# A change to a kernel

A Trainium2 kernel in raw Bass. Each change is traced through the code before it is run; then its result is given, and at the end why.

## The inputs

From the reference program:

~~~python
D_MODEL = 1024
BATCH = 1
SEQ = 128
DEPTH = 2
DEC_BATCH = 1
DEC_SEQ = 1024
PAST_LEN = 128
GRID_W = 64
N_HEADS = 8
N_KV_HEADS = 2
HEAD_DIM = 64
ATTN_WIDTH = N_HEADS * HEAD_DIM
KV_WIDTH = N_KV_HEADS * HEAD_DIM
POOL_WIDTH = D_MODEL - ATTN_WIDTH
POOL_WINDOWS = (2, 4, 8, 16)
N_POOL_GROUPS = len(POOL_WINDOWS)
POOL_GROUP = POOL_WIDTH // N_POOL_GROUPS
FOURIER_WIDTH = D_MODEL // 4
N_FOURIER_GROUPS = 4
FOURIER_GROUP = FOURIER_WIDTH // N_FOURIER_GROUPS
CONV_WIDTH = D_MODEL - FOURIER_WIDTH
CONV_K = 3
D_FF = 2816
FFN_CONV_K = 3
ROPE_THETA = 10000.0
Q_BLOCK = 128
LN_EPS = 1e-6
RMS_EPS = 1e-6
N_EVEN = (DEPTH + 1) // 2
N_ODD = DEPTH // 2
N_ATTN_LAYERS = N_EVEN
IN_EVEN = ATTN_WIDTH + 2 * KV_WIDTH + POOL_WIDTH
IN_ODD = 3 * CONV_WIDTH + FOURIER_WIDTH
DEEPNORM_ALPHA = (2 * DEPTH) ** 0.25
DEEPNORM_BETA = (8 * DEPTH) ** -0.25
kernel_name = 'hybrid_diffusion_prefix_trunk_step'
_drawn_inputs = setup_inputs
def setup_inputs(seed: int = 0) -> dict:
    key = jax.random.key(seed)
    ks = iter(jax.random.split(key, 32))
    def nrm(shape, scale):
        return jax.random.normal(next(ks), shape, jnp.float32) * scale
    D = D_MODEL
    return {
        'x_prompt': nrm((BATCH, SEQ, D), 1.0),
        'x_sample': nrm((DEC_BATCH, DEC_SEQ, D), 1.0),
        'cache_k': nrm((DEC_BATCH, N_ATTN_LAYERS, PAST_LEN, N_KV_HEADS, HEAD_DIM), 1.0),
        'cache_v': nrm((DEC_BATCH, N_ATTN_LAYERS, PAST_LEN, N_KV_HEADS, HEAD_DIM), 1.0),
        'c': nrm((DEC_BATCH, D), 1.0),
        'c_ctx': nrm((D,), 1.0),
        'w_ada': nrm((DEPTH, D, 6 * D), D ** -0.5),
        'b_ada': nrm((DEPTH, 6 * D), 0.02),
        'w_in_even': nrm((N_EVEN, D, IN_EVEN), D ** -0.5),
        'q_norm_g': 1.0 + nrm((N_EVEN, HEAD_DIM), 0.02),
        'k_norm_g': 1.0 + nrm((N_EVEN, HEAD_DIM), 0.02),
        'w_pool': nrm((N_EVEN, N_POOL_GROUPS, POOL_GROUP, POOL_GROUP), POOL_GROUP ** -0.5),
        'pool_scale': 1.0 + nrm((N_EVEN, POOL_WIDTH), 0.02),
        'w_in_odd': nrm((N_ODD, D, IN_ODD), D ** -0.5),
        'conv_w': nrm((N_ODD, CONV_K, CONV_WIDTH), CONV_K ** -0.5),
        'conv_b': nrm((N_ODD, CONV_WIDTH), 0.02),
        'w_out': nrm((DEPTH, D, D), D ** -0.5 * DEEPNORM_BETA),
        'w_up': nrm((DEPTH, D, 2 * D_FF), D ** -0.5),
        'ffn_conv_w': nrm((DEPTH, FFN_CONV_K, D_FF), FFN_CONV_K ** -0.5),
        'ffn_conv_b': nrm((DEPTH, D_FF), 0.02),
        'w_down': nrm((DEPTH, D_FF, D), D_FF ** -0.5 * DEEPNORM_BETA),
        'ln_g': 1.0 + nrm((DEPTH, 2, D), 0.02),
        'ln_b': nrm((DEPTH, 2, D), 0.02),
    }
def setup_inputs(seed=0):
    import zlib
    import numpy as np
    out = dict(_drawn_inputs(seed))
    spreads = {}
    factors = {'cache_k': 8.0,
     'cache_v': 8.0,
     'q_norm_g': 8.0,
     'pool_scale': 25.532,
     'conv_b': 8.0,
     'ffn_conv_b': 8.0}
    for name, (base, spread) in spreads.items():
        noise = np.random.default_rng([zlib.crc32(name.encode()), seed]).standard_normal(out[name].shape)
        drawn = base * np.exp(spread * noise) if base else spread * noise
        out[name] = __import__('jax').numpy.asarray(drawn.astype(out[name].dtype))
    for name, factor in factors.items():
        out[name] = (out[name] * factor).astype(out[name].dtype)
    return out
~~~

## The kernel

This version passes the check below. Parts that the changes do not touch are left out, as marked.

~~~python
from contextlib import ExitStack
import numpy as np
import concourse.bass as bass
from concourse import mybir
F32 = mybir.dt.float32
F32R = mybir.dt.float32r
ALU = mybir.AluOpType
ACT = mybir.ActivationFunctionType
AX_X = mybir.AxisListType.X
P = 128
D = 1024
KD = D // P
# ... lines 13 to 16 left out
CH = 384
NCH = TOK // CH
HD, NH, NKV = 64, 8, 2
G = NH // NKV
AW = NH * HD
QK = AW + NKV * HD
# ... lines 23 to 25 left out
CW = 768
CB = CW // P
FW = D - CW
FB = FW // P
DFF = 2816
NF = DFF // P
NG = NF // 2
ALPHA = 4.0 ** 0.25
EPS = 1e-6
PADW = TOK + 4
PIECES = [[(0, CTX, 1), (CTX, CH - CTX, CTX + 2)]] + [[(c * CH, CH, c * CH + 2)] for c in range(1, NCH)]
PPW = TOK + 24
PPIECES = [[(0, CTX, 8), (CTX, CH - CTX, CTX + 16)]] + [[(c * CH, CH, c * CH + 16)] for c in range(1, NCH)]
# ... lines 39 to 55 stand in the diff
        return 0, m
    if m < 10:
        return 1, m - 6
    return (0, m - 4) if m < 16 else (1, m - 12)
# ... lines 60 to 63 left out
C_ID, C_EDGE, C_SELC, C_SELB, C_EPS, NCON = 0, 128, 192, 194, 450, 452
def constants():
    con = np.zeros((P, NCON), np.float32)
    con[:, C_ID:C_ID + P] = np.eye(P)
    for g, w in enumerate(WINDOWS):
# ... lines 69 to 98 left out
def build(nc, t):
    ctx = ExitStack()
    with ctx:
        base = (nc.sbuf_base + 31) // 32 * 32
        REG = 8 * 2 * TOK * 4
        off_a, off_b = base, base + REG
        off_c = base + 2 * REG
        def at(name, shape, dt, off):
            return nc.alloc_sbuf_tensor_at(name, shape, dt, offset=off)
# ... lines 108 to 122 left out
        conds = fixed("conds", [P, KD, 2])
        fgrp = fixed("fgrp", [P, 4, 2])
        stats = fixed("stats", [P, 3, 48])
        small = fixed("small", [P, 64])
        off_raw_u = end[0]
        raw_u = fixed("raw_u", [P, 2, KD, P])
        raw_d = fixed("raw_d", [P, 2, D])
# ... lines 130 to 133 left out
        ident = con[:, C_ID:C_ID + P]
        eps = con[:, C_EPS:C_EPS + 1]
        ln_y = at("ln_y", [P, 3, D], F32, off_s)
        ln_t = at("ln_t", [P, D], F32, off_s + 12288)
# ... lines 138 to 146 stand in the diff
        k4 = at("k4", [P, NKV, 2, HD], F32, off_s + 22528)
        xn = at("xn", [P, NH + NKV, HD], F32, off_s + 23552)
        rope_a = at("rope_a", [P, NH + NKV, HD], F32, off_s + 26112)
        rope_b = at("rope_b", [P, NH + NKV, HD], F32, off_s + 28672)
        sq = at("sq", [P, NH + NKV, HD], F32, off_s + 31232)
# ... lines 152 to 164 left out
        pt = at("pt", [P, 2, LKB, G, P], F32R, off_a)
# ... lines 166 to 187 left out
        ps = ctx.enter_context(nc.psum_tensor("ps", [P, 8, 512], F32))
        sems = {}
        def sem(name):
            sems[name] = ctx.enter_context(nc.semaphore(name))
            return sems[name]
        s_con = sem("s_con")
        setup_t, setup_c = sem("setup_t"), sem("setup_c")
        u_loaded = [sem(f"u_loaded{i}") for i in range(2)]
        u_hi, u_split, up_done = sem("u_hi"), sem("u_split"), sem("up_done")
# ... lines 197 to 203 stand in the diff
        x_ld = [sem(f"x_ld{i}") for i in range(3)]
        x_st = [sem(f"x_st{i}") for i in range(3)]
        gb_ld, gate_ld, gate_mm, gate_rdy = sem("gb_ld"), sem("gate_ld"), sem("gate_mm"), sem("gate_rdy")
        out_done, out_evac = sem("out_done"), sem("out_evac")
        stat1, sd1, rs1, norm1, x1_rdy = (sem(x) for x in ("stat1", "sd1", "rs1", "norm1", "x1_rdy"))
        stat2, sd2, rs2, z_rdy = (sem(x) for x in ("stat2", "sd2", "rs2", "z_rdy"))
        zt_done, mod_done, act_hi, act_rdy = (sem(x) for x in ("zt_done", "mod_done", "act_hi", "act_rdy"))
        v_step, g_step = sem("v_step"), sem("g_step")
        pp_zero, pool_done = sem("pp_zero"), sem("pool_done")
        g_ld, past_ld = sem("g_ld"), sem("past_ld")
        rope_ld = [sem(f"rope_ld{i}") for i in range(2)]
        qkv_done, qkv_free = sem("qkv_done"), sem("qkv_free")
        sq_done, ss_done, qsd, k_rdy, k_hi, k_lo = (sem(x) for x in ("sq_done", "ss_done", "qsd", "k_rdy", "k_hi", "k_lo"))
        kt_tr, kt_ev, v_hi, v_out, kv_st = (sem(x) for x in ("kt_tr", "kt_ev", "v_hi", "v_out", "kv_st"))
        qs_hi, qs_lo, qt_tr = (sem(x) for x in ("qs_hi", "qs_lo", "qt_tr"))
        s_done, mx_done, exp_done, rinv_done, p_rdy = (sem(x) for x in ("s_done", "mx_done", "exp_done", "rinv_done", "p_rdy"))
        tr_done, th_hi = sem("tr_done"), sem("th_hi")
        t_free = [sem(f"t_free{i}") for i in range(2)]
        pv_done, o_cp, o_sum, m_hi, m_att = (sem(x) for x in ("pv_done", "o_cp", "o_sum", "m_hi", "m_att"))
        ph_hi, ph_lo, mix_done, mix_ev, mix_hi, mix_lo = (sem(x) for x in ("ph_hi", "ph_lo", "mix_done", "mix_ev", "mix_hi", "mix_lo"))
        pads, acc_zero = sem("pads"), sem("acc_zero")
        conv_done, silu_done, h_mul, h_hi, h_rdy = (sem(x) for x in ("conv_done", "silu_done", "h_mul", "h_hi", "h_rdy"))
        down_done, down_added = sem("down_done"), sem("down_added")
        fi_hi, fc_done, fc_hi, fc_lo, pos_hi, pos_lo = (sem(x) for x in (
            "fi_hi", "fc_done", "fc_hi", "fc_lo", "pos_hi", "pos_lo"))
# ... lines 229 to 235 stand in the diff
        w_conv = t["w_in_odd"][0].rearrange("(k p) n -> p k n", p=P)
        def dram_rows(ap, tile):
            return ap[bass.ds(tile * P, P), :]
        def u_source(n, f=None):
            if f is not None:
                l, gate = n
                w, col = t["w_up"][l], gate * DFF + f * P
            elif n < U_FFN0:
                w, col = t["w_in_even"][0], QK + NKV * HD + n * P
            elif n < U_CONV:
                w, col = t["w_in_odd"][0], 3 * CW + (n - U_FOUR) * P
            return w.rearrange("(k p) n -> p k n", p=P)[:, :, bass.ds(col, P)]
# ... lines 248 to 250 left out
        def ada_stored(eng, n):
            for s in range(3):
                eng.wait_ge(ada_st[s], 16 + 16 * len(range(s, n, 3)))
        class Step:
# ... lines 255 to 262 left out
            def live(self, lag):
                return self.i is not None or 0 <= self.base - lag < NT
            def first(self, lag):
                return self.i is None and self.base == lag
        def ln_steps(eng, step, loop=lambda i: None):
# ... lines 268 to 271 left out
                for s in range(3, 6):
                    step(Step(s, i))
            loop(None)
            for s in range(9, 11):
# ... lines 276 to 288 stand in the diff
                self.q, self.last, self.ctx = q, last, q is None
                self.uses = t_uses(self.ctx, last)
                first_latent = len(t_uses(True, False)) + 2
                self.half = 0 if self.ctx else q * (len(t_uses(False, False)) // 2) + first_latent // 2
                self.rounds = 1 if self.ctx else 3
                self.nk = 1 if self.ctx else LKB
                self.head0 = 0 if self.ctx else q * NH + NH
                self.unit0 = 0 if self.ctx else q * 2 + 2
                self.round0 = 0 if self.ctx else q * (3 * NH) + NH
                self.key0 = LAT + PAST if self.ctx else 0
            def loc(self, use):
                if use[0] == "q" and use[1] == 0 and not self.ctx:
                    return use[2] - 2
                return self.uses[use]
            def wait_bank(self, eng, loc):
                eng.wait_ge(t_free[loc % 2], self.half + (loc // 2 + 1))
            def wait_evac(self, eng, loc):
                eng.wait_ge(t_free[loc % 2], self.half + (loc // 2 + 2))
        assert len(t_uses(True, False)) % 2 == 0 and len(t_uses(False, False)) % 2 == 0
# ... lines 308 to 336 stand in the diff
        @block.sync
        def _(sp):
            sp.dma_start(con[:], t["k_con"]).then_inc(s_con, 16)
            sp.dma_start(prow[0:8, 3, :], t["c"].rearrange("a (k p) -> (a k) p", p=P)).then_inc(s_con, 16)
            sp.dma_start(prow[8:16, 3, :], t["c_ctx"].rearrange("(k p) -> k p", p=P)).then_inc(s_con, 16)
            for l in range(2):
                sp.dma_start(prow[0:66, l, :], t["ffn_conv_w"][l].rearrange("j (k p) -> (j k) p", p=P)).then_inc(s_con, 16)
                sp.dma_start(prow[66:88, l, :], t["ffn_conv_b"][l:l + 1].rearrange("a (k p) -> (a k) p", p=P)).then_inc(s_con, 16)
            sp.dma_start(prow[0:18, 2, :], t["conv_w"][0].rearrange("j (k p) -> (j k) p", p=P)).then_inc(s_con, 16)
            sp.dma_start(prow[18:24, 2, :], t["conv_b"].rearrange("a (k p) -> (a k) p", p=P)).then_inc(s_con, 16)
            sp.dma_start(prow[24:28, 2, :], t["pool_scale"].rearrange("a (k p) -> (a k) p", p=P)).then_inc(s_con, 16)
            def d_unit(n, src, width=D):
                sp.wait_ge(d_split, n + 1)
                sp.dma_start(raw_d[:, n % 2, 0:width], src).then_inc(d_loaded[n % 2], 16)
# ... lines 351 to 361 stand in the diff
                    sp.wait_ge(act_rdy, NT if stored == 16 else 3 * NT)
                for n in ns:
                    l, j = n // 4, CHUNKS[n % 4]
                    if n >= 2:
# ... lines 366 to 484 left out
            for e in range(1, 6):
                n = U_CONV + 6 * (CB // 2 - 1) + e
                col = (0, 2 * CW, CW)[e % 3] + (CB - 2 + e // 3) * P
# ... lines 488 to 500 left out
        def _(gp):
# ... lines 502 to 511 left out
            for g, w in enumerate(WINDOWS):
                bufs, i, width, first, last = (pool_t1, pool_t2), 0, 2, 1, PPW
                chain(gp.tensor_tensor(bufs[0][:, 1:PPW], pp[:, g, 0:PPW - 1], pp[:, g, 1:PPW], ALU.add))
                while width < w:
                    h = width // 2
                    cur, nxt = bufs[i % 2], bufs[(i + 1) % 2]
                    first, last = first + h, last - h
                    chain(gp.tensor_tensor(nxt[:, first:last], cur[:, first - h:last - h], cur[:, first + h:last + h], ALU.add))
                    width, i = width * 2, i + 1
                cur, nxt = bufs[i % 2], bufs[(i + 1) % 2]
# ... lines 522 to 525 left out
                for j, (start, n) in enumerate(((8, CTX), (CTX + 16, LAT))):
                    chain(gp.tensor_scalar(nxt[:, start:start + n], cur[:, start:start + n], 1.0 / w, 0.0, ALU.mult, ALU.add))
                    o = gp.tensor_tensor(pp[:, g, start:start + n], nxt[:, start:start + n], pp[:, g, start:start + n], ALU.subtract)
                    if g == NPG - 1 and j == 1:
                        o.then_inc(pool_done, 1)
# ... lines 531 to 538 stand in the diff
                    gp.tensor_tensor(sl, sl, small[:, 16 + h % 4:17 + h % 4].broadcast_to([P, tile.nk * P]), ALU.mult).then_inc(p_rdy, 1)
            att_steps(gp, step, lambda tile: None)
            def ln_affine(kind):
                i1 = LN[kind]["i1"]
# ... lines 543 to 571 left out
        def _(act):
            def copy(o, i):
                return act.activation(o, i, ACT.Copy)
            act.wait_ge(setup_t, 4)
            copy(par[:], ps[:, 0, 0:220]).then_inc(setup_c, 1)
            act.activation(conds[:].rearrange("p k c -> p c k"), ps[:, 0, 204:220].rearrange("p (c k) -> p c k", c=2), ACT.Silu).then_inc(setup_c, 1)
            def d_hi_at(slot, count, dst, width=D):
                act.wait_ge(d_loaded[slot], count * 16)
# ... lines 580 to 588 stand in the diff
                act.dma_start(ada[l, :, bass.ds(col, 512)], ada_row[0:2, m % 3, :]).then_inc(ada_st[m % 3], 16)
            for m in range(4):
                ada_evac(m)
            def ln_act(kind, dest):
# ... lines 593 to 595 left out
                def gate(k):
# ... lines 597 to 599 left out
                    copy(ln_g[:].rearrange("p (a n) -> p a n", a=2), ps[:, 6:8, :]).then_inc(gate_rdy, 1)
# ... lines 601 to 693 left out
            def qs_round(tile, j):
# ... lines 695 to 699 left out
                else:
                    src = q_lat[:, bass.ds(tile.q + j // 2, 1), kv * 256:(kv + 1) * 256].rearrange("p a (h d) -> p (a h) d", h=G)
                copy(qs[:, :, 0, 0, :].bitcast(F32R), src)
                copy(qs[:, :, 0, 1, :].bitcast(F32R), src).then_inc(qs_hi, 1)
            def qt_evac(tile, j):
                act.wait_ge(qt_tr, tile.unit0 + (j + 1))
                for r in range(2):
                    bank = tile.loc(("q", j, r)) % 2
                    copy(qt[:, j % 2, 2 * r:2 * r + 2, :, :].rearrange("p h a t -> p (h a t)"), ps[:, 6 + bank, :]).then_inc(t_free[bank], 1)
            def first(tile):
                if tile.ctx:
                    act.wait_ge(qkv_free, NT)
                qs_round(tile, 0)
# ... lines 713 to 733 stand in the diff
                    nb, nw = (3, CH) if tile.nk > 1 else (1, P)
# ... lines 735 to 744 stand in the diff
                    act.wait_ge(o_sum, tile.unit0 + (j + 1))
                    tile.wait_evac(act, loc)
                    tk = 0 if tile.ctx else tile.q + 1
                    copy(act_b[:, 2 * j:2 * j + 2, 0, bass.ds(tk * P, P)], o_f[:]).then_inc(m_hi, 1)
# ... lines 749 to 751 left out
            for g in range(NPG):
                for start, u0, n in ((8, 0, CTX), (CTX + 16, CTX, LAT)):
                    o = copy(ph[:, g, 0, u0:u0 + n], pp[:, g, start:start + n])
# ... lines 755 to 845 left out
            with act.Fori(0, CB // 2) as i:
                for j in range(2):
# ... lines 848 to 856 left out
                    for c in range(NCH):
                        act.wait_ge(cm_rdy, b * 3 + (c + 4))
                        copy(act_a[:, bass.ds(b, 1), 0, c * CH:(c + 1) * CH].rearrange("p a n -> p (a n)"), c_m[:, c * CH:(c + 1) * CH]).then_inc(cm_hi, 1)
# ... lines 860 to 866 left out
        def _(v):
            class Chain:
                def __init__(self):
                    self.n, self.i, self.per, self.start = 0, None, 0, 0
                def __call__(self, ins):
                    self.n += 1
                    ins.then_inc(v_step, 1)
                    v.wait_ge(v_step, self.n if self.i is None else self.i * self.per + self.n)
# ... lines 875 to 878 left out
                    self.n, self.i = self.start + passes * self.per, None
            chain = Chain()
            def lo(dst, src, hi):
# ... lines 882 to 891 stand in the diff
                lo(uw[:, slot, 1, :, :], raw_u[:, slot, :, :], uw[:, slot, 0, :, :]).then_inc(u_split, 1)
            def cols_of(ns):
                for n in ns:
# ... lines 895 to 969 left out
            def qkv_tile(tile, par2, ctx_tile, half=None):
# ... lines 971 to 1002 left out
                v.tensor_tensor(xk[:], rope_a[:, NH:, :], rope_b[:, NH:, :], ALU.add).then_inc(k_rdy, 1)
# ... lines 1004 to 1011 left out
            def qs_split(tile, j):
                v.wait_ge(qs_hi, tile.unit0 + (j + 1))
                kv = j % 2
                if tile.ctx:
                    src = q_ctx[:, kv * G:(kv + 1) * G, :]
                else:
                    src = q_lat[:, bass.ds(tile.q + j // 2, 1), kv * 256:(kv + 1) * 256].rearrange("p a (h d) -> p (a h) d", h=G)
# ... lines 1019 to 1040 stand in the diff
                        v.tensor_tensor(o_f[HD * odd:HD * odd + HD, :, :],
                                        ps[0:HD, 6 + bank, :].rearrange("p (a h t) -> p a h t", h=2, t=P)[:, :, odd, :],
                                        o_t[0:HD, :, :].rearrange("p (a h) t -> p a h t", h=2)[:, :, odd, :], ALU.add).then_inc(done, 1)
                    v.wait_ge(m_hi, tile.unit0 + (j + 1))
                    tk = 0 if tile.ctx else tile.q + 1
# ... lines 1046 to 1053 stand in the diff
            for g in range(NPG):
                v.wait_ge(ph_hi, g + 1)
                for start, u0, n in ((8, 0, CTX), (CTX + 16, CTX, LAT)):
                    o = lo(ph[:, g, 1, u0:u0 + n], pp[:, g, start:start + n], ph[:, g, 0, u0:u0 + n])
# ... lines 1058 to 1062 left out
            for g in range(NPG):
                wo_lo(0, g, D_OUT0)
                v.wait_ge(mix_hi, g + 1)
                lo(act_b[:, 4 + g, 1, :], mf[:], act_b[:, 4 + g, 0, :]).then_inc(mix_lo, 1)
# ... lines 1067 to 1159 left out
            with v.Fori(0, CB // 2) as i:
                chain.enter(i, 7)
                chain(v.tensor_copy(fgrp[:], taps6[:, :, bass.ds(i * 2, 2)]))
                for j in range(2):
# ... lines 1164 to 1167 left out
                    b0 = 3 * ((3 * j + 1) % 2)
# ... lines 1169 to 1178 left out
                    b0 = 3 * ((3 * j + 2) % 2)
# ... lines 1180 to 1184 left out
                    for c in range(NCH):
                        v.wait_ge(cm_hi, b * 3 + (c + 1))
                        sl = slice(c * CH, (c + 1) * CH)
                        line = "p a n -> p (a n)"
                        lo(act_a[:, bass.ds(b, 1), 1, sl].rearrange(line), c_m[:, sl], act_a[:, bass.ds(b, 1), 0, sl].rearrange(line)).then_inc(cm_lo, 1)
# ... lines 1190 to 1195 left out
        @block.tensor
        def _(pe):
            PASSES = ((0, 0), (0, 1), (1, 0))
            pe.wait_ge(s_con, 16 * 10)
# ... lines 1200 to 1213 stand in the diff
                    if n >= 2:
                        pe.wait_ge(cols_done, n - 1)
                    for k in range(KD):
                        mm = pe.matmul(ps[:, 6 + n % 2, 2 * k:2 * k + 2], bias_row[n % 2][0:3, k * P:(k + 1) * P], con[0:3, C_SELC:C_SELC + 2],
                                       start=True, stop=True)
                    mm.then_inc(brow_mm, 1)
# ... lines 1220 to 1223 left out
            def gate(cond, i1):
                for h in range(2):
                    mm = pe.matmul(ps[:, 6 + h, :], con[0:3, C_SELB + P * cond:C_SELB + P * (cond + 1)], ln_u[0:3, 512 * h:512 * (h + 1)],
                                   start=True, stop=True)
                mm.then_inc(gate_mm, 1)
            def ln_turn(tile, i4):
# ... lines 1230 to 1232 left out
                for k in range(KD):
                    mm = pe.transpose(ps[:, 6 + k // 4, (k % 4) * P:(k % 4 + 1) * P], ln_z[:, k * P:(k + 1) * P], ident)
                mm.then_inc(zt_done, 1)
# ... lines 1236 to 1240 left out
            def ln_mid(l, kind, src):
                i1, i4 = LN[kind]["i1"], LN[kind]["i4"]
                def project(tile):
                    if tile >= 3:
                        pe.wait_ge(out_evac, NT * i1 + tile - 2)
                    for h in range(2):
                        for k in range(KD):
                            for a, w in PASSES:
                                mm = pe.matmul(ps[:, 2 * (tile % 3) + h, :], src[:, k, a, tile * P:(tile + 1) * P], wo[l][:, k, w, 512 * h:512 * (h + 1)],
# ... lines 1250 to 1260 left out
            def chunk(out, u_slot, src, c):
                for k in range(KD):
                    for w, a in PASSES:
                        mm = pe.matmul(out, uw[:, u_slot, w, k, :], src[:, k, a, c * CH:(c + 1) * CH],
# ... lines 1265 to 1287 left out
            def qkv(tile):
# ... lines 1289 to 1291 left out
                for k in range(KD):
                    for a, w in PASSES:
# ... lines 1294 to 1296 left out
                        mm = pe.matmul(ps[:, 2 * par2 + 1, 0:256], x, wkv[:, k, w, :], start=st, stop=sp_)
                mm.then_inc(qkv_done, 1)
            def turn_keys(idx):
# ... lines 1300 to 1302 left out
                for kv in range(NKV):
                    mm = pe.transpose(ps[:, 4 + idx % 2, kv * P:(kv + 1) * P], k4[:, kv, :, :].rearrange("p a d -> p (a d)"), ident)
# ... lines 1305 to 1313 left out
            def turn_queries(tile, j):
                pe.wait_ge(qs_lo, tile.unit0 + (j + 1))
                for r in range(2):
                    loc = tile.loc(("q", j, r))
                    tile.wait_bank(pe, loc)
                    for h in range(2):
                        for a in range(2):
                            mm = pe.transpose(ps[:, 6 + loc % 2, (2 * h + a) * P:(2 * h + a + 1) * P],
                                              qs[:, 2 * r + h, a, :, :].rearrange("p b d -> p (b d)"), ident)
                mm.then_inc(qt_tr, 1)
            def first(tile):
                if tile.ctx:
                    pe.wait_ge(qkv_free, NT)
                    pe.wait_ge(kt_ev, NT + 1)
# ... lines 1328 to 1334 stand in the diff
                    if h % 4 == 0:
                        for r in range(2):
                            tile.wait_evac(pe, tile.loc(("q", j, r)))
                    if tile.ctx:
                        if h >= 2:
                            pe.wait_ge(exp_done, h - 1)
                    else:
                        pe.wait_ge(exp_done, tile.head0 + (h - 1))
                    for c in range(3 if tile.nk > 1 else 1):
                        nw = CH if tile.nk > 1 else P
                        k0 = tile.key0 + c * CH
                        for a in range(2):
                            mm = pe.matmul(ps[:, 3 * (h % 2) + c, 0:nw], qt[:, j % 2, h % 4, a, :], kt[:, j % 2, k0:k0 + nw],
# ... lines 1348 to 1354 stand in the diff
                        tile.wait_bank(pe, loc)
                        for b in range(min(3, tile.nk)):
                            mm = pe.transpose(ps[:, 6 + loc % 2, b * P:(b + 1) * P], prob[:, h % 4, (3 * r + b) * P:(3 * r + b + 1) * P], ident)
                        mm.then_inc(tr_done, 1)
                    if h % 4 == 3:
                        j = h // 4
                        loc = tile.loc(("o", j, 0))
                        tile.wait_bank(pe, loc)
                        tile.wait_evac(pe, loc - 1)
                        for a in range(2):
                            for kb in range(tile.nk):
                                mm = pe.matmul(ps[:, 6 + loc % 2, :], vhl[:, tile.key0 // P + kb, j, :, :].rearrange("p a d -> p (a d)"),
                                               pt[:, a, kb, :, :].rearrange("p h t -> p (h t)"),
                                               start=(a, kb) == (0, 0), stop=(a, kb) == (1, tile.nk - 1))
                        mm.then_inc(pv_done, 1)
            att_steps(pe, step, first)
            pe.wait_ge(d_split, D_WPOOL + 3)
            for g in range(NPG):
# ... lines 1373 to 1375 left out
                for c in range(NCH):
                    for w, a in PASSES:
                        mm = pe.matmul(ps[:, 3 * (g % 2) + c, 0:CH], wp[:, w, g, :], ph[:, g, a, c * CH:(c + 1) * CH],
# ... lines 1379 to 1393 left out
            def ffn(l, u0, d0):
                with pe.Fori(0, NG) as g:
                    up_units(g, l, u0)
                    pe.wait_ge(d_split, g * 2 + (d0 + 4))
                    for j in range(2 * NT):
# ... lines 1399 to 1402 left out
                        for b in range(2):
                            for a, w in PASSES:
                                mm = pe.matmul(ps[:, 6 + h, :], hh[l][:, b, a, tile * P:(tile + 1) * P], dw[:, b, w, 512 * h:512 * (h + 1)],
# ... lines 1406 to 1434 left out
            for tile in range(NT):
                if tile >= 2:
                    pe.wait_ge(fc_lo, tile - 1)
                for b in range(FB):
                    for a, w in PASSES:
                        mm = pe.matmul(ps[:, 6 + tile % 2, 2 * P * b:2 * P * (b + 1)], f_in[:, b, a, tile * P:(tile + 1) * P], chan[:, w, :],
# ... lines 1441 to 1446 left out
            for b in range(FB):
                for s in range(2):
                    for a, w in PASSES:
                        mm = pe.matmul(ps[:, 4 + b, 0:P], f_part(0, a, b, s), dw[:, 0, w, s * P:(s + 1) * P],
                                       start=(s, a, w) == (0, 0, 0), stop=(s, a, w) == (1, 1, 0))
            mm.then_inc(d_used, 1)
            for k in range(16):
                pe.wait_ge(d_split, D_TAB + k + 3)
                for b in range(FB):
                    for h in range(2):
                        for a, w in PASSES:
                            mm = pe.matmul(ps[:, 2 * b + h, :], f_part(1 + k // 2, a, b, k % 2), dw[:, (k + 1) % 2, w, 512 * h:512 * (h + 1)],
# ... lines 1459 to 1493 left out
~~~

## The check

Each version is built for the chip and then run in the instruction-level simulator with its race detector on. The run must end, and the outputs must be finite and agree with the reference within bounds. A version can fail by a data race, a semaphore race, a deadlock, NaN or inf, wrong values, a read of memory that it has not written, or a refusal by the build. The simulator fills memory that was never written with NaN and refuses most reads of bytes that still belong to an earlier tile.

## Change 1, to the kernel above

~~~diff
--- before.py
+++ after.py
@@ -39,17 +39,16 @@
 NKEY = LAT + PAST + CTX
 LKB = (LAT + PAST) // P
 U_POOL, U_FFN0, U_FOUR, U_CONV, U_FFN1 = 0, 4, 4 + 4 * NG, 6 + 4 * NG, 24 + 4 * NG
-D_ADA0 = 0
-D_QKV = D_ADA0 + 4 * 16
+D_QKV = 0
 D_WPOOL = D_QKV + 8
 D_OUT0 = D_WPOOL + 1
 D_DOWN0 = D_OUT0 + 8
-D_ADA1 = D_DOWN0 + NF
-D_CHAN = D_ADA1 + 4 * 8
+D_CHAN = D_DOWN0 + NF
 D_CTAB = D_CHAN + 1
 D_TAB = D_CTAB + 1
 D_OUT1 = D_TAB + 16
 D_DOWN1 = D_OUT1 + 8
+ADA_SLOTS = 6
 CHUNKS = (0, 1, 3, 4)
 def ada_half(m):
     if m < 6:
@@ -138,9 +137,10 @@
         ln_z = at("ln_z", [P, D], F32, off_s + 16384)
         ln_u = at("ln_u", [P, D], F32, off_s + 20480)
         ln_g = at("ln_g", [P, D], F32, off_s + 24576)
+        ada_w = [at(f"ada_w{i}", [P, ADA_SLOTS, 2, 512], F32, o) for i, o in enumerate((off_b, off_a + 45056))]
         ada_row = at("ada_row", [P, 3, 512], F32, off_s + 28672)
         bias_row = [at(f"bias_row{i}", [P, D], F32, off_s + 20480 + 4096 * i) for i in range(2)]
-        prow = at("prow", [P, 4, P], F32, off_b + 16384)
+        prow = at("prow", [P, 4, P], F32, off_a)
         kt = at("kt", [P, NKV, NKEY], F32R, off_s)
         vhl = at("vhl", [P, NKEY // P, NKV, 2, HD], F32R, off_s + 10240)
         q_ctx = at("q_ctx", [P, NH, HD], F32, off_s + 20480)
@@ -197,7 +197,8 @@
         bank_free = [sem(f"bank_free{i}") for i in range(2)]
         d_loaded = [sem(f"d_loaded{i}") for i in range(2)]
         d_hi, d_split, d_used = sem("d_hi"), sem("d_split"), sem("d_used")
-        ada_bank = sem("ada_bank")
+        ada_ld = [sem(f"ada_ld{i}") for i in range(ADA_SLOTS)]
+        ada_used, ada_bank = sem("ada_used"), sem("ada_bank")
         ada_st = [sem(f"ada_st{i}") for i in range(3)]
         brow = [sem(f"brow{i}") for i in range(2)]
         brow_mm, cols_done = sem("brow_mm"), sem("cols_done")
@@ -229,7 +230,7 @@
         ch_rdy, cp_rdy, cm_rdy, cm_hi, cm_lo = (sem(x) for x in ("ch_rdy", "cp_rdy", "cm_rdy", "cm_hi", "cm_lo"))
         g_mul = sem("g_mul")
         CREDITS = [(u_split, 2), (up_done, 6), (bank_free[0], 3), (bank_free[1], 3), (d_split, 2), (d_used, 2),
-                   (ada_bank, 3), (ada_st[0], 16), (ada_st[1], 16), (ada_st[2], 16), (conv_done, 1), (silu_done, 1), (h_mul, 3),
+                   (ada_used, ADA_SLOTS), (ada_bank, 3), (ada_st[0], 16), (ada_st[1], 16), (ada_st[2], 16), (conv_done, 1), (silu_done, 1), (h_mul, 3),
                    (down_added, 2), (cp_rdy, 3), (cm_rdy, 3), (t_free[0], 1), (t_free[1], 1)]
         xs = t["xs"]
         ada = t["ada"]
@@ -276,13 +277,13 @@
                 step(Step(s))
         def t_uses(ctx_tile, last):
             order = [("q", 0, 0), ("q", 0, 1)] if ctx_tile else []
-            for s in range(1, 9):
-                nxt = (s - 1) // 4 + 1
-                if s % 4 == 1 and not (nxt > 1 and (ctx_tile or last)):
+            for h in range(NH):
+                nxt = h // 4 + 1
+                if h % 4 == 0 and not (nxt > 1 and (ctx_tile or last)):
                     order += [("q", nxt, 0), ("q", nxt, 1)]
-                order += [("t", s - 1, r) for r in range(1 if ctx_tile else 3)]
-                if (s - 1) % 4 == 3:
-                    order += [("o", (s - 1) // 4, 0)]
+                order += [("t", h, r) for r in range(1 if ctx_tile else 3)]
+                if h % 4 == 3:
+                    order += [("o", h // 4, 0)]
             return {u: n for n, u in enumerate(order)}
         class QTile:
             def __init__(self, q, last=False):
@@ -308,29 +309,31 @@
         def att_steps(eng, step, first, loop=lambda i: None):
             c = QTile(None)
             first(c)
-            for s in range(-1, 9):
+            for s in range(-1, 10):
                 step(c, s)
             q0 = QTile(0)
             first(q0)
-            for s in (-1, 0):
+            for s in (-1, 0, 1):
                 step(q0, s)
             with eng.Fori(0, NQ - 1) as q:
                 loop(q)
                 tile = QTile(q)
-                for s in range(1, 9):
+                for s in range(2, 10):
                     step(tile, s)
             loop(None)
             tile = QTile(NQ - 1, last=True)
-            for s in range(1, 9):
+            for s in range(2, 10):
                 step(tile, s)
         def has_score(tile, s):
             return s + 1 < NH or not (tile.ctx or tile.last)
+        def has_exp(tile, s):
+            return s >= 0 and (s < NH or not (tile.ctx or tile.last))
         def has_trans(s):
-            return 0 <= s - 1 < NH
+            return 0 <= s - 2 < NH
         def turns_queries(tile, s):
-            return s in (1, 5) and not (s == 5 and (tile.ctx or tile.last))
+            return s in (2, 6) and not (s == 6 and (tile.ctx or tile.last))
         def rounds_queries(tile, s):
-            return s in (0, 4, 8) and not (s > 0 and (tile.ctx or tile.last))
+            return s in (1, 5, 9) and not (s > 1 and (tile.ctx or tile.last))
         def conv_unit(i, e):
             return i * 6 + (U_CONV + e), i * 3 + (U_CONV // 2 + e // 2), e % 2
         block = ctx.enter_context(nc.Block())
@@ -351,11 +354,11 @@
             def ada_units(m, i=None):
                 l, half = ada_half(m)
                 col = half * 512 if i is None else i * 1536 + half * 512
-                n = 4 * m if m < 16 else D_ADA1 + 4 * (m - 16)
                 w = t["w_ada"][l].rearrange("(u kk p) n -> u p kk n", kk=2, p=P)
                 for u in range(4):
-                    sp.wait_ge(d_split, n + u + 1 if i is None else i * 12 + (n + u + 1))
-                    sp.dma_start(raw_d[:, (n + u) % 2, :].rearrange("p (kk n) -> p kk n", kk=2), w[u][:, :, bass.ds(col, 512)]).then_inc(d_loaded[(n + u) % 2], 16)
+                    a = 4 * m + u
+                    sp.wait_ge(ada_used, a + 1 if i is None else i * 12 + (a + 1))
+                    sp.dma_start(ada_w[m >= 16][:, a % ADA_SLOTS, :, :], w[u][:, :, bass.ds(col, 512)]).then_inc(ada_ld[a % ADA_SLOTS], 16)
             def bias_rows(ns, stored):
                 ada_stored(sp, stored)
                 if stored > 4:
@@ -531,8 +534,8 @@
                     else:
                         chain(o)
             def step(tile, s):
-                if has_score(tile, s):
-                    h = s + 1
+                if has_exp(tile, s):
+                    h = s
                     i = tile.head0 + h
                     gp.wait_ge(rinv_done, i + 1)
                     sl = prob[:, h % 4, 0:tile.nk * P]
@@ -580,9 +583,9 @@
                 copy(dst, raw_d[:, slot, 0:width]).then_inc(d_hi, 1)
             def ada_evac(m, i=None):
                 l, half = ada_half(m)
-                used = (4 * m if m < 16 else D_ADA1 + 4 * (m - 16)) + 6
+                used = ADA_SLOTS + 4 * m + 4
                 col = half * 512 if i is None else i * 1536 + half * 512
-                act.wait_ge(d_split, used if i is None else i * 12 + used)
+                act.wait_ge(ada_used, used if i is None else i * 12 + used)
                 act.wait_ge(ada_st[m % 3], 16 * (m // 3 + 1) if i is None else i * 16 + 16 * (m // 3 + 1))
                 copy(ada_row[0:2, m % 3, :], ps[0:2, m % 3, :]).then_inc(ada_bank, 1)
                 act.wait_ge(ada_bank, m + 4 if i is None else i * 3 + (m + 4))
@@ -713,21 +716,22 @@
                 qt_evac(tile, 0)
             def step(tile, s):
                 if turns_queries(tile, s):
-                    qt_evac(tile, (s - 1) // 4 + 1)
-                if has_trans(s):
-                    h = s - 1
-                    nb = min(3, tile.nk)
-                    for r in range(tile.rounds):
-                        bank = tile.loc(("t", h, r)) % 2
-                        act.wait_ge(tr_done, tile.round0 + (tile.rounds * h + r + 1))
-                        copy(pt[:, 0, 3 * r:3 * r + nb, h % 4, :], ps[:, 6 + bank, 0:nb * P].rearrange("p (b t) -> p b t", b=nb)).then_inc(th_hi, 1)
-                if has_score(tile, s):
-                    h = s + 1
+                    qt_evac(tile, (s - 2) // 4 + 1)
+                def round_turned(r):
+                    h, nb = s - 2, min(3, tile.nk)
+                    bank = tile.loc(("t", h, r)) % 2
+                    act.wait_ge(tr_done, tile.round0 + (tile.rounds * h + r + 1))
+                    copy(pt[:, 0, 3 * r:3 * r + nb, h % 4, :], ps[:, 6 + bank, 0:nb * P].rearrange("p (b t) -> p b t", b=nb)).then_inc(th_hi, 1)
+                rounds = range(tile.rounds) if has_trans(s) else ()
+                for r in rounds[:2]:
+                    round_turned(r)
+                if has_exp(tile, s):
+                    h = s
                     act.wait_ge(mx_done, tile.head0 + (h + 1))
                     if tile.ctx:
                         if h >= 4:
                             act.wait_ge(tr_done, h - 3)
-                    elif isinstance(tile.q, int) and h < 4:
+                    elif isinstance(tile.q, int) and tile.q == 0 and h < 4:
                         act.wait_ge(tr_done, NH + h - 3)
                     else:
                         act.wait_ge(tr_done, tile.round0 + 3 * (h - 3))
@@ -735,10 +739,12 @@
                     b0 = 3 * (h % 2)
                     act.activation(prob[:, h % 4, 0:nb * nw].rearrange("p (b n) -> p b n", b=nb), ps[:, b0:b0 + nb, 0:nw],
                                    ACT.Exp, bias=small[:, h % 4:h % 4 + 1], scale=1.0, accum_out=small[:, 8 + h % 4:9 + h % 4]).then_inc(exp_done, 1)
+                for r in rounds[2:]:
+                    round_turned(r)
                 if rounds_queries(tile, s):
                     qs_round(tile, s // 4 + 1)
-                if has_trans(s) and (s - 1) % 4 == 3:
-                    j = (s - 1) // 4
+                if has_trans(s) and (s - 2) % 4 == 3:
+                    j = (s - 2) // 4
                     loc = tile.loc(("o", j, 0))
                     act.wait_ge(pv_done, tile.unit0 + (j + 1))
                     copy(o_t[0:HD, :, :], ps[HD:P, 6 + loc % 2, :].rearrange("p (h t) -> p h t", h=G)).then_inc(o_cp, 1)
@@ -882,10 +888,8 @@
                 return v.tensor_tensor(dst, src, hi.bitcast(F32), ALU.subtract)
             def heads(ap):
                 return ap.rearrange("p (h d) -> p h d", d=HD)
-            def unsplit(n):
-                return 4 * 16 if n < D_ADA1 else 4 * 24
             def d_lo_at(n, slot, dst, hi, width=D, g=None):
-                v.wait_ge(d_hi, n + 1 - unsplit(n) if g is None else g * 2 + (n + 1 - unsplit(n)))
+                v.wait_ge(d_hi, n + 1 if g is None else g * 2 + (n + 1))
                 lo(dst, raw_d[:, slot, 0:width], hi).then_inc(d_split, 1)
             def u_lo_at(n, half, slot):
                 v.wait_ge(u_hi, n + 1)
@@ -1019,22 +1023,22 @@
                 lo(qs[:, :, 1, 0, :].bitcast(F32R), src, qs[:, :, 0, 0, :])
                 lo(qs[:, :, 1, 1, :].bitcast(F32R), src, qs[:, :, 0, 1, :]).then_inc(qs_lo, 1)
             def step(tile, s):
-                if has_score(tile, s):
-                    h = s + 1
-                    nb, nw = (3, CH) if tile.nk > 1 else (1, P)
-                    b0 = 3 * (h % 2)
-                    v.wait_ge(s_done, tile.head0 + (h + 1))
-                    v.tensor_reduce(small[:, h % 4:h % 4 + 1], ps[:, b0:b0 + nb, 0:nw], mybir.AxisListType.XY, ALU.max, negate=True).then_inc(mx_done, 1)
-                if has_trans(s):
-                    h = s - 1
-                    nb = min(3, tile.nk)
-                    for r in range(tile.rounds):
-                        bank = tile.loc(("t", h, r)) % 2
-                        v.wait_ge(th_hi, tile.round0 + (tile.rounds * h + r + 1))
-                        lo(pt[:, 1, 3 * r:3 * r + nb, h % 4, :], ps[:, 6 + bank, 0:nb * P].rearrange("p (b t) -> p b t", b=nb),
-                           pt[:, 0, 3 * r:3 * r + nb, h % 4, :]).then_inc(t_free[bank], 1)
-                if has_trans(s) and (s - 1) % 4 == 3:
-                    j = (s - 1) // 4
+                def split_turned(r):
+                    h, nb = s - 2, min(3, tile.nk)
+                    bank = tile.loc(("t", h, r)) % 2
+                    v.wait_ge(th_hi, tile.round0 + (tile.rounds * h + r + 1))
+                    lo(pt[:, 1, 3 * r:3 * r + nb, h % 4, :], ps[:, 6 + bank, 0:nb * P].rearrange("p (b t) -> p b t", b=nb),
+                       pt[:, 0, 3 * r:3 * r + nb, h % 4, :]).then_inc(t_free[bank], 1)
+                rounds = range(tile.rounds) if has_trans(s) else ()
+                for r in rounds[:2]:
+                    split_turned(r)
+                if has_exp(tile, s):
+                    v.wait_ge(exp_done, tile.head0 + (s + 1))
+                    v.reciprocal(small[:, 16 + s % 4:17 + s % 4], small[:, 8 + s % 4:9 + s % 4]).then_inc(rinv_done, 1)
+                for r in rounds[2:]:
+                    split_turned(r)
+                if has_trans(s) and (s - 2) % 4 == 3:
+                    j = (s - 2) // 4
                     bank = tile.loc(("o", j, 0)) % 2
                     v.wait_ge(o_cp, tile.unit0 + (j + 1))
                     for odd, done in ((0, o_sum), (1, t_free[bank])):
@@ -1046,8 +1050,10 @@
                     lo(act_b[:, 2 * j:2 * j + 2, 1, bass.ds(tk * P, P)], o_f[:], act_b[:, 2 * j:2 * j + 2, 0, bass.ds(tk * P, P)]).then_inc(m_att, 1)
                 if has_score(tile, s):
                     h = s + 1
-                    v.wait_ge(exp_done, tile.head0 + (h + 1))
-                    v.reciprocal(small[:, 16 + h % 4:17 + h % 4], small[:, 8 + h % 4:9 + h % 4]).then_inc(rinv_done, 1)
+                    nb, nw = (3, CH) if tile.nk > 1 else (1, P)
+                    b0 = 3 * (h % 2)
+                    v.wait_ge(s_done, tile.head0 + (h + 1))
+                    v.tensor_reduce(small[:, h % 4:h % 4 + 1], ps[:, b0:b0 + nb, 0:nw], mybir.AxisListType.XY, ALU.max, negate=True).then_inc(mx_done, 1)
                 if rounds_queries(tile, s):
                     qs_split(tile, s // 4 + 1)
             att_steps(v, step, lambda tile: qs_split(tile, 0))
@@ -1200,14 +1206,14 @@
             for o, rows, i in ((0, 88, 0), (88, 88, 1), (176, 28, 2), (204, 16, 3)):
                 pe.transpose(ps[:, 0, o:o + rows], prow[0:rows, i, :], ident[0:rows, 0:rows]).then_inc(setup_t, 1)
             def ada_block(m):
-                n = 4 * m if m < 16 else D_ADA1 + 4 * (m - 16)
                 pe.wait_ge(ada_bank, m + 1)
                 for u in range(4):
-                    pe.wait_ge(d_loaded[(n + u) % 2], 16 * ((n + u) // 2 + 1))
+                    a = 4 * m + u
+                    pe.wait_ge(ada_ld[a % ADA_SLOTS], 16 * (a // ADA_SLOTS + 1))
                     for kk in range(2):
-                        mm = pe.matmul(ps[0:2, m % 3, :], conds[:, 2 * u + kk, :], raw_d[:, (n + u) % 2, kk * 512:(kk + 1) * 512],
+                        mm = pe.matmul(ps[0:2, m % 3, :], conds[:, 2 * u + kk, :], ada_w[m >= 16][:, a % ADA_SLOTS, kk, :],
                                        start=(u, kk) == (0, 0), stop=(u, kk) == (3, 1))
-                    mm.then_inc(d_split, 1)
+                    mm.then_inc(ada_used, 1)
             def cols_mm(ns):
                 for n in ns:
                     pe.wait_ge(brow[n % 2], 32 * (n // 2 + 1))
@@ -1328,7 +1334,7 @@
                 turn_queries(tile, 0)
             def step(tile, s):
                 if turns_queries(tile, s):
-                    turn_queries(tile, (s - 1) // 4 + 1)
+                    turn_queries(tile, (s - 2) // 4 + 1)
                 if has_score(tile, s):
                     h = s + 1
                     j = h // 4
@@ -1348,7 +1354,7 @@
                                            start=a == 0, stop=a == 1)
                     mm.then_inc(s_done, 1)
                 if has_trans(s):
-                    h = s - 1
+                    h = s - 2
                     pe.wait_ge(p_rdy, tile.head0 + (h + 1))
                     for r in range(tile.rounds):
                         loc = tile.loc(("t", h, r))
~~~

### Trace

1. The hunks, in order.
 - Constants: `D_ADA0` and `D_ADA1` go, so the `D_*` numbers shrink. `ADA_SLOTS = 6` is new.
 - Layout: two `ada_w` buffers, at `off_b` and `off_a + 45056`. `prow` moves to `off_a`.
 - Semaphores: `ada_ld[0..5]` and `ada_used`, with credit 6.
 - `t_uses` is rewritten over heads.
 - `att_steps` and its predicates: exp at h = s, trans at h = s-2, scores still at h = s+1.
 - SP `ada_units`, ACT `ada_evac` and PE `ada_block` move to the new slots.
 - GpSimd scaling moves to h = s. ACT and DVE steps are reordered around the exp. `unsplit` goes.

2. Bytes. `ada_w` takes 6\*2\*512\*4 = 24576 per partition. TOK is 3\*384 = 1152, so REG is 73728. The second buffer ends at 45056+24576 = 69632, inside region A. `prow` takes 2048 at `off_a`. No pool grows. Semaphores rise by 7 to roughly 120 on the printed lines.

3. Ada slot counts. Unit a waits `ada_used >= a + 1`. With credit 6, unit 6 waits for 7, so unit 0 has been consumed. Unit 63 waits for 64, so unit 57 is done, and it was the last user of slot 3. PE waits `ada_ld[a % 6] >= 16*(a//6+1)`: unit 6 needs 32 on slot 0. The second DMA on a slot starts only after the first was consumed, so two in-flight loads never share a count. In a runtime trip `i*12` is a multiple of 6, so the static slot stays correct, and the column step of 1536 is three halves, 12 units.

4. Ada evacuation. `used = 6 + 4*m + 4`: m=0 needs 10, i.e. all four units. m=15 needs 70. With i=1 and m=10 it needs 62, exactly m=13's 6+52+4. `ada_bank` is untouched. The matmul operands are F32 from SBUF, K=128, N=512, one bank: legal.

5. D stream. Apart from its credit, `d_split` is now incremented only by DVE `lo`. Unit 0 waits for 1 against credit 2, and DVE waits `d_hi >= n+1`. Before, 64 ada units preceded QKV and 32 preceded CHAN. Both are even, so slot parity survives. `d_hi` used to be reduced by 64 or 96 for exactly the units now gone from n. The `d_hi_at` counts are passed from left-out calls.

6. Bank-use order. The new `t_uses` substitutes h = s-1 and gives the same lists: 12 uses for ctx, 30 for a middle tile. PE at s=2 turns queries j=1 and then head 0; at s=6 it turns j=2 and then head 4. That matches the list. `(s-2)//4+1` gives 1 and 2. `rounds_queries` at 1, 5, 9 with `s//4+1` gives 1, 2, 3, each before its turn at 2, 6 and the next tile's 2.

7. Trip boundaries. q0's prologue does scores 0,1,2 and exps 0,1. Loop trip q does scores 3..10, exps 2..9 and trans 0..7. The next trip starts at score 3 and exp 2, so nothing is skipped. The last tile's scores stop at 7 (s=6), its exps at s=7 and its trans at s=9. Ctx runs to s=9, which covers head 7.

8. Does exp overwrite `prob` before its transpose? Ctx h>=4 waits `h-3`. q0 h=0 and h=1 wait 5 and 6, ctx heads 4 and 5 transposed. In trip q=0, h=2 waits 8-3 = 5 while ctx head 6 needs 7: short by itself. ACT has just run `round_turned(0)` for head 0, which waits `tr_done >= 9`; that closes it. For q>=1, h=2 waits round0-3, exactly the previous head 6. h=8 waits round0+15, exactly head 4. The last tile now takes this branch as well, since its q is not 0.

9. Scores against PSUM readers. Score h waits `exp_done >= head0+h-1`, the exp of h-2 in the same three banks. The DVE max of h-2 precedes that exp through `mx_done`. The max of s+1 follows `s_done`. No two engines share a score bank unordered.

10. Deadlock with the new order? At step s PE does score s+1 (needs exp s-1), then trans s-2 (needs p_rdy s-2, and that exp was two steps ago). Rounds 0 and 1 are evacuated by ACT and DVE before exp s. Round 2 needs bank r0 free, which DVE's first split gives. Exp s needs max s, issued by DVE at the end of step s-1. The reciprocal needs exp s, and ACT puts exp before its round 2 as well. PV waits for round 2's split, which follows the reciprocal on DVE and never needs max s+1. No cycle appears.

11. `qt` and score h=4 at s=3: its evacuation was turned at s=2. h=8 at s=7 uses the turn of s=6, while slot 0's old heads 0..3 were scored by s=2. `pt`: ACT writes head 4 at s=6, after `wait_ge(pv_done, ...)` in s=5. PV for j reads both halves after `wait_evac(pe, loc - 1)`, and DVE splits in order.

12. `small`. Max s+1 overwrites the column of exp s-3, and DVE has waited for `exp_done` of s. The reciprocal of h follows exp h, which waited for transpose h-4, which waited for `p_rdy` h-4. GpSimd's column read is therefore finished. GpSimd touches SBUF only.

13. Aliasing of `ada_w[0]`. It covers `off_b` to +24576. The attention results in `act_b` blocks 0..3 take the first 36864 bytes, and they are written by ACT and DVE after ACT's layer-0 evacuations. Where `wkv`, `pp` and `q_lat` lie is left out. `prow` at `off_a` is read by the setup transposes before `conds` exists, ahead of any activation.

14. Aliasing of `ada_w[1]`. Units for m>=16 land at `off_a + 45056`. Unit 64 waits only `ada_used >= 65`, i.e. unit 58, which is long past. The former `d_split` wait, which trailed the FFN0 down weights, is gone. Can this DMA land while FFN0 still reads region A? The SP lines between FFN0 and these units, and the choice of FFN0's source buffer, are left out, so a wait there can be neither confirmed nor denied. This is the open point.

15. Weighing. Attention counts, slot counts and numbering all close on printed lines. The riskiest new access is the m>=16 load into region A; its ordering depends on unseen SP lines, and no printed line shows a collision. Among the printed accesses the riskiest is exp h=2 in trip 0, closed by `act.wait_ge(tr_done, ...)` in `round_turned`. The forecast is a pass, with a data race as the leading alternative.

Verdict before the run: it passes the check (chance of passing: 70 in 100).

### Result

The version passed the check.

## Why change 1 passed

A near version failed with a data race:

~~~text
RaceCondition: Single-core race (core 0)
WRITE(ada_w0_67) without proper synchronization with prior op WRITE(prow_72) that updates s_con to 32, but this WRITE only waited on s_con >= 0. Both are SDMA packets (numbered per (queue, engine) ring, over the whole run, in the order their producers registered them): prior is packets on HWDGE queue of SP (qSPDynamicHW) engines 0,1,2,3,4,5,6,7 (#1 on engine 0); current is packets on HWDGE queue of SP (qSPDynamicHW) engines 0,1,2,3,4,5,6,7,8,9,10,11,12,13,14,15 (#14 on engine 0): the two DMAs spray these bytes over their engines differently (or the simulator does not know which engine moves wh [cut]
[cut]
~~~

From that version to this one (the hunks that bear on the fault; 6 others are left out):

~~~diff
--- before.py
+++ after.py
@@ -141,5 +141,5 @@
         ada_row = at("ada_row", [P, 3, 512], F32, off_s + 28672)
         bias_row = [at(f"bias_row{i}", [P, D], F32, off_s + 20480 + 4096 * i) for i in range(2)]
-        prow = at("prow", [P, 4, P], F32, off_b + 16384)
+        prow = at("prow", [P, 4, P], F32, off_a)
         kt = at("kt", [P, NKV, NKEY], F32R, off_s)
         vhl = at("vhl", [P, NKEY // P, NKV, 2, HD], F32R, off_s + 10240)
@@ -278,11 +278,11 @@
         def t_uses(ctx_tile, last):
             order = [("q", 0, 0), ("q", 0, 1)] if ctx_tile else []
-            for s in range(1, 9):
-                nxt = (s - 1) // 4 + 1
-                if s % 4 == 1 and not (nxt > 1 and (ctx_tile or last)):
+            for h in range(NH):
+                nxt = h // 4 + 1
+                if h % 4 == 0 and not (nxt > 1 and (ctx_tile or last)):
                     order += [("q", nxt, 0), ("q", nxt, 1)]
-                order += [("t", s - 1, r) for r in range(1 if ctx_tile else 3)]
-                if (s - 1) % 4 == 3:
-                    order += [("o", (s - 1) // 4, 0)]
+                order += [("t", h, r) for r in range(1 if ctx_tile else 3)]
+                if h % 4 == 3:
+                    order += [("o", h // 4, 0)]
             return {u: n for n, u in enumerate(order)}
         class QTile:
@@ -533,6 +535,6 @@
                         chain(o)
             def step(tile, s):
-                if has_score(tile, s):
-                    h = s + 1
+                if has_exp(tile, s):
+                    h = s
                     i = tile.head0 + h
                     gp.wait_ge(rinv_done, i + 1)
@@ -1019,20 +1024,20 @@
                 lo(qs[:, :, 1, 1, :].bitcast(F32R), src, qs[:, :, 0, 1, :]).then_inc(qs_lo, 1)
             def step(tile, s):
-                if has_score(tile, s):
-                    h = s + 1
-                    nb, nw = (3, CH) if tile.nk > 1 else (1, P)
-                    b0 = 3 * (h % 2)
-                    v.wait_ge(s_done, tile.head0 + (h + 1))
-                    v.tensor_reduce(small[:, h % 4:h % 4 + 1], ps[:, b0:b0 + nb, 0:nw], mybir.AxisListType.XY, ALU.max, negate=True).then_inc(mx_done, 1)
-                if has_trans(s):
-                    h = s - 1
-                    nb = min(3, tile.nk)
-                    for r in range(tile.rounds):
-                        bank = tile.loc(("t", h, r)) % 2
-                        v.wait_ge(th_hi, tile.round0 + (tile.rounds * h + r + 1))
-                        lo(pt[:, 1, 3 * r:3 * r + nb, h % 4, :], ps[:, 6 + bank, 0:nb * P].rearrange("p (b t) -> p b t", b=nb),
-                           pt[:, 0, 3 * r:3 * r + nb, h % 4, :]).then_inc(t_free[bank], 1)
-                if has_trans(s) and (s - 1) % 4 == 3:
-                    j = (s - 1) // 4
+                def split_turned(r):
+                    h, nb = s - 2, min(3, tile.nk)
+                    bank = tile.loc(("t", h, r)) % 2
+                    v.wait_ge(th_hi, tile.round0 + (tile.rounds * h + r + 1))
+                    lo(pt[:, 1, 3 * r:3 * r + nb, h % 4, :], ps[:, 6 + bank, 0:nb * P].rearrange("p (b t) -> p b t", b=nb),
+                       pt[:, 0, 3 * r:3 * r + nb, h % 4, :]).then_inc(t_free[bank], 1)
+                rounds = range(tile.rounds) if has_trans(s) else ()
+                for r in rounds[:2]:
+                    split_turned(r)
+                if has_exp(tile, s):
+                    v.wait_ge(exp_done, tile.head0 + (s + 1))
+                    v.reciprocal(small[:, 16 + s % 4:17 + s % 4], small[:, 8 + s % 4:9 + s % 4]).then_inc(rinv_done, 1)
+                for r in rounds[2:]:
+                    split_turned(r)
+                if has_trans(s) and (s - 2) % 4 == 3:
+                    j = (s - 2) // 4
                     bank = tile.loc(("o", j, 0)) % 2
                     v.wait_ge(o_cp, tile.unit0 + (j + 1))
~~~

The riskiest spot is the start of the run. SP issues the constant loads into `prow`, then the first adaptive weight loads. `CREDITS` gives `(ada_used, ADA_SLOTS)`, so `sp.wait_ge(ada_used, a + 1 ...)` passes at once for units 0 to 5. Nothing in that wait refers to `s_con` or to the setup transposes that read `prow`.

Those six loads fill `ada_w[0]`, bytes 0 to 24576 after `off_b`, 4096 per slot. The near version kept `prow` at `off_b + 16384`, 2048 bytes, inside slot 4 (16384 to 20480).

Its message fits: the prior write raises `s_con` to 32, which is the second constant load (`t["c"]`, 8 rows, engines 0 to 7). Ten constant loads precede the units, so #14 on engine 0, counted from #0, is likely unit 4, the slot 4 load. The write "only waited on s_con >= 0".

Here `prow = at("prow", [P, 4, P], F32, off_a)` uses bytes 0 to 2048 of region A. That is clear of `ada_w[0]` in region B and of `ada_w[1]`, which begins at `off_a + 45056`.

The Trainium skill's page "DMA: Bandwidth & Descriptors" says that one queue does not order two DMAs' writes. Disjoint bytes therefore decide the case. The near version also had the older attention schedule, so its message says nothing about the new one.

The trace in hindsight. The forecast was right. Steps 2 and 13 give the deciding addresses, but neither says that the first six loads run unordered against `prow`, nor that the old place lay in slot 4; the real risk was closed only in part.

Step 6 is false: "12 uses for ctx". The count is 2 + 2 query uses, 8 transposes and 2 outputs, 14; the parity assert still holds.

Step 8 holds for trip 0: the h=2 wait is only 5, and the earlier `round_turned` wait of 9 covers the needed 7.

Steps 13 and 14 rested on left-out lines: the placement and first use of the activations, and what orders the m>=16 loads against earlier readers of region A. The pass settles both for the simulator; the chip was not run.

To carry over. When loads move to a new ring of slots whose first waits pass on initial credits, lay every slot's byte range against each buffer live at that moment, including setup constants loaded on the same queue.
